# A change to a kernel

A Trainium2 kernel in Tile. Each change is traced through the code before it is run; then its result is given, and at the end why.

## The inputs

From the reference program:

~~~python
D_MODEL = 1024
BATCH = 1
SEQ = 2048
DEPTH = 1
D_MIX = D_MODEL
HG_WIDTH = D_MIX // 2
HG_HEAD_DIM = 128
HG_HEADS = HG_WIDTH // HG_HEAD_DIM
HG_CHUNK = 64
SW_WIDTH = D_MIX - HG_WIDTH
SW_HEAD_DIM = 64
SW_Q_HEADS = SW_WIDTH // SW_HEAD_DIM
SW_KV_HEADS = SW_Q_HEADS // 4
SW_KV_WIDTH = SW_KV_HEADS * SW_HEAD_DIM
WINDOW = 128
ROPE_THETA = 500000.0
ROPE_DIM = SW_HEAD_DIM // 4
DN_ALPHA = (2.0 * DEPTH) ** 0.25
DN_BETA = (8.0 * DEPTH) ** -0.25
LN_EPS = 1e-5
RMS_EPS = 1e-6
IN_SIZES = (HG_WIDTH, HG_WIDTH, HG_WIDTH, HG_WIDTH, SW_WIDTH, SW_KV_WIDTH, SW_KV_WIDTH, SW_WIDTH)
IN_WIDTH = sum(IN_SIZES)
IN_SPLITS = tuple(int(s) for s in np.cumsum(IN_SIZES)[:-1])
_first_inputs = first_inputs
_narrow_inputs = first_inputs
DEPTH_2 = 2
MIX_WIDTH = D_MODEL
BRANCH = MIX_WIDTH // 2
GLA_HEADS = 4
GLA_DK = BRANCH // 2 // GLA_HEADS
GLA_DV = BRANCH // GLA_HEADS
GLA_RANK = 16
GLA_TAU = 16.0
GLA_CHUNK = 64
SGU_GROUPS = 4
SGU_CHUNK = 128
RET_HEADS = 4
CHUNK = 64
def setup_inputs(seed=0):
    out = dict(first_inputs(seed))
    for name, value in second_inputs(seed + 1).items():
        if name != "x":
            out[name + "_2"] = value
    for name, value in third_inputs(seed + 2).items():
        if name != "x":
            out[name + "_3"] = value
    return out
def setup_inputs(seed=0):
    import zlib
    import numpy as np
    out = dict(_drawn_inputs(seed))
    spreads = {}
    factors = {'sinks': 2.676, 'l0_b_a_2': 3.179, 'l0_sgu_ln_b_2': 6.712, 'ml_b_i_3': 8.0}
    for name, (base, spread) in spreads.items():
        noise = np.random.default_rng([zlib.crc32(name.encode()), seed]).standard_normal(out[name].shape)
        drawn = base * np.exp(spread * noise) if base else spread * noise
        out[name] = __import__('jax').numpy.asarray(drawn.astype(out[name].dtype))
    for name, factor in factors.items():
        out[name] = (out[name] * factor).astype(out[name].dtype)
    return out
~~~

## The kernel

This version passes the check below. Parts that the changes do not touch are left out, as marked.

~~~python
from contextlib import ExitStack
import numpy as np
import concourse.bass as bass
import concourse.tile as tile
from concourse import mybir
from concourse._compat import with_exitstack
from concourse.masks import make_identity
F32 = mybir.dt.float32
F32R = mybir.dt.float32r
I32 = mybir.dt.int32
U8 = mybir.dt.uint8
BF16 = mybir.dt.bfloat16
AF = mybir.ActivationFunctionType
ALU = mybir.AluOpType
AX = mybir.AxisListType
PSUM = bass.MemoryType.PSUM
D = 1024
T = 2048
TB = 512
NB = T // TB
NEGB = -1e30
ALPHA1 = float(2.0 ** 0.25)
ALPHA2 = float(4.0 ** 0.25)
RS3 = float(0.375 ** 0.5)
def _r(a, b):
    return np.arange(a, b)
_RET_PERM = np.concatenate([_r(0, 16), _r(32, 48), _r(16, 32), _r(48, 64)])
def _retperm(base):
    return [np.concatenate([base + (2 * g + i) * 64 + _RET_PERM for i in range(2)]) for g in range(2)]
def _grp(base, n):
    return [_r(base + 128 * g, base + 128 * g + 128) for g in range(n)]
# ... lines 32 to 47 left out
def chunks_per_tile(n):
    return 8 if n == 128 else (4 if n == 256 else 2)
def pack_in(w, layer):
    w = np.asarray(w, dtype=np.float32)
    out = []
    for mode, cols in plan(layer):
        s = w[:, cols]
        n = len(cols)
        per = chunks_per_tile(n)
        s = s.reshape(8 // per, per, 128, n).transpose(0, 2, 1, 3).reshape(8 // per, 128, per * n)
        out.append(np.concatenate([s, np.zeros((8 // per, 128, 1024 - per * n), np.float32)], axis=2))
    return np.ascontiguousarray(np.concatenate(out, axis=0))
ORDER = {1: (4, 5, 6, 7, 0, 1, 2, 3), 2: (4, 5, 6, 7, 0, 1, 2, 3), 3: (4, 5, 6, 7, 0, 1, 2, 3), 4: (0, 1, 6, 7, 2, 3, 4, 5)}
def pack_out(w, layer):
    w = np.asarray(w, dtype=np.float32)
    w = w.reshape(8, 128, D)[list(ORDER[layer])]
    s = w.reshape(4, 2, 128, 2, 512).transpose(3, 0, 2, 1, 4).reshape(8, 128, 1024)
    return np.ascontiguousarray(s)
def _const_tables():
# ... lines 67 to 72 left out
    C = np.ones((128, T), f32)
    S = np.zeros((128, T), f32)
# ... lines 75 to 82 left out
    band = np.where((j > tq) & (j <= tq + 128), 0.0, NEGB).astype(f32)
# ... lines 84 to 109 left out
COLS = {}
# ... lines 111 to 116 left out
NCOL = _n
# ... lines 118 to 131 left out
    def put(name, a):
        o, w = COLS[name]
        a = np.asarray(a)
        cols[:a.shape[0], o:o + w] = a.reshape(a.shape[0], w)
# ... lines 136 to 175 left out
    bias = np.where(valid[:, None, :], g["att_rel_bias_3"][0][:, idx].transpose(1, 0, 2), np.float32(NEGB)).astype(f32)
# ... lines 177 to 185 left out
class Build:
    def __init__(self, ctx, tc, I, O, layers=(1, 2, 3, 4), nblk=NB):
        self.tc, self.nc, self.I, self.O = tc, tc.nc, I, O
        self.layers, self.nblk = layers, nblk
        pool = lambda name, bufs, **k: ctx.enter_context(tc.tile_pool(name=name, bufs=bufs, **k))
# ... lines 191 to 201 left out
    def const(self, shape, dt, name):
        return self.c1.tile(shape, dt, tag=name, name=name)
    def u(self, shape=(128, 512), dt=F32):
        return self.up.tile(list(shape), dt, tag="u", name="u")
    def t(self, shape=(128, 512), dt=F32):
        return self.tp.tile(list(shape), dt, tag="t", name="t")
    def g(self, shape=(128, 512)):
        return self.tp.tile(list(shape), F32, tag="g", name="g", bufs=2)
    def hp(self):
        return self.tc.high_priority(offset=2500)
    def later(self, n):
        return self.tc.high_priority(offset=-n)
    def tb(self):
        return self.tp.tile([128, 544], F32, tag="tb", name="tb", bufs=3)
    def pw(self):
        return self.tp.tile([128, 640], F32, tag="pw", name="pw", bufs=3)
    def big(self, i, shape, dt):
        return self.bp.tile(shape, dt, tag=f"big{i}", name="big")
    def s(self, n, tag):
        for w, bufs in ((8, 40), (16, 6), (24, 4), (32, 4), (64, 2)):
            if n <= w:
                return self.sp.tile([128, n], F32, tag=f"s{w}", name=tag, bufs=bufs)
    def acc(self):
        return self.ps_a.tile([128, 512], F32, tag="acc", name="acc")
    def mm(self):
        return self.ps_m.tile([128, 512], F32, tag="mm", name="mm")
    def col(self, name, i=0, n=1, p0=0, p1=128):
        o, w = COLS[name]
        return self.cols[p0:p1, o + i:o + i + n]
    def act(self, out, in_, f, scale=1.0, bias=0.0, accum=None):
        if isinstance(bias, float) and bias != 0.0:
            bias = self.cbias(bias)[:in_.shape[0]]
        if accum is None:
            return self.nc.scalar.activation(out, in_, f, bias=bias, scale=scale)
        return self.nc.scalar.activation(out, in_, f, bias=bias, scale=scale, accum_out=accum)
    def cbias(self, v):
        if v not in self.cb:
            t = self.const([128, 1], F32, f"cb{len(self.cb)}")
            self.nc.vector.memset(t, v)
            self.cb[v] = t
        return self.cb[v]
    def stt(self, out, in0, s, in1, op0, op1):
        return self.nc.vector.scalar_tensor_tensor(out, in0, s, in1, op0, op1)
    def tt(self, out, a, b, op, eng=None):
        return (eng or self.nc.vector).tensor_tensor(out, a, b, op)
    def ts(self, out, a, s1, s2, op0, op1=None, eng=None):
        eng = eng or self.nc.vector
        if op1 is None:
            return eng.tensor_scalar(out, a, s1, None, op0)
        return eng.tensor_scalar(out, a, s1, s2, op0, op1)
    def mmul(self, out, lhsT, rhs, start=True, stop=True):
        return self.nc.tensor.matmul(out, lhsT, rhs, start=start, stop=stop)
    def tr(self, out, in_):
        return self.nc.tensor.transpose(out, in_, self.ident)
    def rstd(self, y, v):
        q = self.s(v.shape[1], "nq")
        self.ts(y.bitcast(I32), v.bitcast(I32), -0.5, 1597463007.0, ALU.mult, ALU.add)
        self.stt(q, y, -0.5, y, ALU.mult, ALU.mult)
        self.tt(q, q, v, ALU.mult)
        self.stt(y, q, 1.5, y, ALU.add, ALU.mult)
        self.stt(q, y, RS3, y, ALU.mult, ALU.mult)
        self.tt(q, q, v, ALU.mult)
        self.stt(q, q, -1.25 / RS3, q, ALU.add, ALU.mult)
        self.stt(y, q, 1.875, y, ALU.add, ALU.mult)
# ... lines 266 to 297 left out
        self.kv = None
# ... lines 299 to 301 left out
        e0, e1, mx = self.s(4, "e0"), self.s(4, "e1"), self.s(4, "e2")
# ... lines 303 to 323 left out
        self.nsk = self.const([128, 8], F32, "nsk")
# ... lines 325 to 351 left out
    def weight(self, src, n=1024, eng=None):
        nc = self.nc
        with self.hp():
            st = self.wst.tile([128, n], F32, tag="wst", name="wst")
            nc.sync.dma_start(st, src[:, 0:n])
            hi = self.whl.tile([128, n], F32R, tag="whi", name="whi")
            lo = self.whl.tile([128, n], F32R, tag="wlo", name="wlo")
            nc.scalar.copy(hi, st)
            self.tt(lo, st, hi.bitcast(F32), ALU.subtract, eng)
        return hi, lo
    def next_w(self, n=1024, eng=None):
        w = self.weight(self.wi[self.wpos], n, eng)
        self.wpos += 1
        return w
    def group(self, ps, w, a, b):
        hi, lo = [x.rearrange("p (k c) -> p k c", k=8) for x in w]
        for k in range(8):
            self.mmul(ps[:, a:b], hi[:, k], self.ah[:, k, a:b], start=(k == 0), stop=False)
            self.mmul(ps[:, a:b], hi[:, k], self.al[:, k, a:b], start=False, stop=False)
            self.mmul(ps[:, a:b], lo[:, k], self.ah[:, k, a:b], start=False, stop=(k == 7))
    def in_b(self):
        ps = self.acc()
        self.group(ps, self.next_w(), 0, TB)
        return ps
    def in_b4(self):
        ps, ws = [], []
        for g in range(4):
            ps.append(self.acc())
            ws.append(self.next_w())
            self.group(ps[g], ws[g], 0, 256)
            if g < 2:
                self.flush()
        for g in range(4):
            self.group(ps[g], ws[g], 256, 512)
        self.flush()
        return ps
    def flush(self):
        if self.pending:
            self.pending.pop(0)()
    def in_a(self, n=512, hook=None):
        per = chunks_per_tile(n)
        acc = [self.acc() for _ in range(4)]
        for j in range(8 // per):
# ... lines 395 to 397 left out
            for t in range(4):
                c = slice(t * 128, t * 128 + 128)
                for i in range(per):
                    k = j * per + i
                    self.mmul(acc[t][:, 0:n], self.ah[:, k, c], hi[:, i], start=(k == 0), stop=False)
                    self.mmul(acc[t][:, 0:n], self.ah[:, k, c], lo[:, i], start=False, stop=False)
                    self.mmul(acc[t][:, 0:n], self.al[:, k, c], hi[:, i], start=False, stop=(k == 7))
            if hook:
                hook(j)
        return acc
    def gate(self, ps, out, half=0.5):
        with self.hp():
            self.act(out, ps, AF.Tanh, scale=half)
            self.stt(out, out, 1.0, ps, ALU.add, ALU.mult)
    def load_x(self, b):
        nc = self.nc
        for t in range(4):
            c = slice(t * 128, t * 128 + 128)
            for i in range(2):
                st = self.u()
                nc.sync.dma_start(st, self.I["xt"][b, t, :, i * 512:i * 512 + 512])
                h = self.ah[:, 4 * i:4 * i + 4, c]
                nc.scalar.copy(h, c4(st))
                self.tt(self.al[:, 4 * i:4 * i + 4, c], c4(st), h.bitcast(F32), ALU.subtract)
    def load_xr(self, b):
        self.xr = self.big(b % 2, [128, 4, D], F32)
        for t in range(4):
            self.nc.sync.dma_start(self.xr[:, t], self.I["xr"][b, t])
    def split_mix(self, p, views, scale):
        nc = self.nc
        ps = self.mm()
        for t in range(4):
            self.tr(ps[:, t * 128:t * 128 + 128], views[t])
        self.act(self.ah[:, p], ps, AF.Copy, scale=scale)
        self.stt(self.al[:, p], ps, scale, self.ah[:, p].bitcast(F32), ALU.mult, ALU.subtract)
    def split_ch(self, p, k):
        m = self.mix[:, (k - 4) * 1024 + 512:(k - 4) * 1024 + 1024]
        self.nc.scalar.copy(self.ah[:, p], m)
        self.tt(self.al[:, p], m, self.ah[:, p].bitcast(F32), ALU.subtract, self.nc.gpsimd)
    def mixv(self, t, k):
        return self.mix[:, t * 1024 + k * 128:t * 1024 + k * 128 + 128]
    def out_proj(self, layer, b, split):
# ... lines 440 to 443 left out
        if layer < 4:
            lng, lnb = [self.u() for _ in range(2)], [self.u() for _ in range(2)]
            for i in range(2):
                nc.sync.dma_start(lng[i], self.I["lnp"][2 * layer - 2:2 * layer - 1, i * 512:i * 512 + 512].partition_broadcast(128))
                nc.sync.dma_start(lnb[i], self.I["lnp"][2 * layer - 1:2 * layer, i * 512:i * 512 + 512].partition_broadcast(128))
        acc = [self.acc() for _ in range(4)]
        for j in range(4):
            hi, lo = self.weight(wo[j])
# ... lines 452 to 455 left out
            for i in range(2):
                for t in range(4):
                    self.out_mm(acc[t], t, 2 * j + i, hi[:, i], lo[:, i])
        sts = []
        for t in range(4):
            x = self.xr[:, t, 0:512]
            self.stt(x, x, alpha, acc[t], ALU.mult, ALU.add)
            if layer < 4:
                st = self.s(12, "bst")
                nc.vector.bn_stats(st[:, 0:6], x)
                sts.append(st)
        ws = []
        acc = [self.acc() for _ in range(4)]
        for j in range(4):
            hi, lo = self.weight(wo[4 + j])
            ws.append((hi.rearrange("p (k c) -> p k c", k=2), lo.rearrange("p (k c) -> p k c", k=2)))
            if j == 0:
                for i in range(2):
                    for t in range(4):
                        self.out_mm(acc[t], t, i, ws[0][0][:, i], ws[0][1][:, i])
        for t in range(4):
            for k in range(2, 8):
                hi, lo = ws[k // 2]
                self.out_mm(acc[t], t, k, hi[:, k % 2], lo[:, k % 2])
                if k == 4 and t > 1 and not last:
                    if t == 2:
# ... lines 482 to 484 left out
            x = self.xr[:, t, 512:1024]
            self.stt(x, x, alpha, acc[t], ALU.mult, ALU.add)
            if layer == 4:
                nc.sync.dma_start(self.O[b * TB + t * 128:b * TB + t * 128 + 128, :], self.xr[:, t])
# ... lines 489 to 495 left out
            if not last and t % 2 == 0:
                nm = self.s(1, "nm")
                self.stt(nm, mv[:, 0:1], -1.0, y, ALU.mult, ALU.mult)
                self.act(x, x, AF.Identity, scale=y, bias=nm)
                continue
            for i in range(2):
# ... lines 502 to 506 left out
        if not last:
            self.pending = [lambda: self.split_x(layer, 2, lng, lnb), lambda: self.split_done(layer, 3)]
            if layer == 3:
                self.pending.append(self.rms_row)
    def rms_row(self):
        ss = self.s(8, "ss8")
        for t in range(4):
            for i in range(2):
                sq = self.t()
                self.act(sq, self.xr[:, t, i * 512:i * 512 + 512], AF.Square, accum=ss[:, 4 * i + t:4 * i + t + 1])
        v = self.s(4, "v4")
        self.tt(v, ss[:, 0:4], ss[:, 4:8], ALU.add)
        self.ts(v, v, 1.0 / D, 1e-6, ALU.mult, ALU.add)
        self.rstd(self.rs[:, 0:4], v)
        self.rms_cols()
    def rms_cols(self):
        self.ts(self.rs[:, 4:8], self.rs[:, 0:4], 0.5, None, ALU.mult)
        self.tt(self.rs[:, 8:12], self.rs[:, 0:4], self.rs[:, 0:4], ALU.mult)
        ps = self.mm()
        for t in range(4):
            self.mmul(ps[:, t * 128:t * 128 + 128], self.rs[:, t:t + 1].to_broadcast([128, 128]), self.ident)
        self.RS = self.u()
        self.nc.scalar.copy(self.RS, ps)
# ... lines 530 to 543 left out
    def split_x(self, layer, t, lng, lnb):
        x = self.xr[:, t]
        c = slice(t * 128, t * 128 + 128)
        for j in range(2):
            ps = self.mm()
            for i in range(4):
                k = 4 * j + i
                self.tr(ps[:, i * 128:i * 128 + 128], x[:, k * 128:k * 128 + 128])
            f = self.t()
            for i in range(4):
                k = 8 * (layer - 1) + 4 * j + i
                o = slice(i * 128, i * 128 + 128)
                self.act(f[:, o], ps[:, o], AF.Identity, scale=self.lgn[:, k:k + 1], bias=self.lbn[:, k:k + 1])
            h = self.ah[:, 4 * j:4 * j + 4, c]
            self.nc.vector.tensor_copy(h, c4(f))
# ... lines 559 to 563 left out
    def split_done(self, layer, t):
        x = self.xr[:, t]
        c = slice(t * 128, t * 128 + 128)
        for j in range(2):
            ps = self.mm()
            for i in range(4):
                k = 4 * j + i
                self.tr(ps[:, i * 128:i * 128 + 128], x[:, k * 128:k * 128 + 128])
            h, l = self.ah[:, 4 * j:4 * j + 4, c], self.al[:, 4 * j:4 * j + 4, c]
            if layer < 3:
# ... lines 574 to 581 left out
    def out_mm(self, ps, t, k, hi, lo):
        c = slice(t * 128, t * 128 + 128)
        self.mmul(ps, self.ah[:, k, c], hi, start=(k == 0), stop=False)
        self.mmul(ps, self.ah[:, k, c], lo, start=False, stop=False)
        self.mmul(ps, self.al[:, k, c], hi, start=False, stop=(k == 7))
    def lconst(self, layer, b):
        n = {1: 1280, 2: 1792, 3: 1024, 4: 1920}[layer]
        t = self.lp.tile([128, 1920], F32, tag="lc", name="lc")
        src = self.I[f"lc{layer}"]
        if layer == 1:
            src = src[b]
        self.nc.sync.dma_start(t[:, 0:n], src)
        return t
# ... lines 595 to 603 left out
        self.act(eN, eP, AF.Exp, scale=-scale)
        self.act(eP, eP, AF.Exp, scale=scale)
        em = self.s(12, "em")
        self.act(em, sm, AF.Exp, scale=scale)
        return eP, eN, em
    def masked(self, ps):
        am = self.am[self.am_i]
        self.am_i ^= 1
        self.nc.vector.copy_predicated(c4(am), self.cmask.unsqueeze(1).to_broadcast([128, 4, 128]), c4(ps))
        return am
    def trans4(self, src):
        ps = self.mm()
        for t in range(4):
            self.tr(ps[:, t * 128:t * 128 + 128], src[:, t * 128:t * 128 + 128])
        out = self.t()
        self.nc.scalar.copy(out, ps)
        return out
    def rms_to_mix(self, ps, h, eps):
        ss = self.s(4, "ss")
        for t in range(4):
            self.act(self.mixv(t, h), ps[:, t * 128:t * 128 + 128], AF.Square, accum=ss[:, t:t + 1])
        v = self.s(4, "v4")
        self.ts(v, ss, 1.0 / 128, eps, ALU.mult, ALU.add)
        y = self.s(4, "y4")
        self.rstd(y, v)
        dst = self.mix.rearrange("p (t c) -> p t c", t=4)[:, :, h * 128:h * 128 + 128]
        self.tt(dst, c4(ps), y.unsqueeze(2).to_broadcast([128, 4, 128]), ALU.mult)
    def gate_mix(self, accs, c0, n=512, half=None):
        for t in range(4):
            g = self.g((128, n))
            self.gate(accs[t][:, 0:n], g, 0.5 if half is None else half[:, t:t + 1])
            m = self.mix[:, t * 1024 + c0:t * 1024 + c0 + n]
            self.tt(m, m, g, ALU.mult, self.nc.gpsimd)
    def v_from(self, accs, scale=None):
        with self.hp():
            for t in range(4):
                if scale is None:
                    self.nc.scalar.copy(self.vb[:, t, :, 0:128], c4(accs[t]))
                else:
                    self.act(self.vb[:, t, :, 0:128], c4(accs[t]), AF.Copy, scale=scale[:, t:t + 1])
    def rope1(self, ps, out, C, S):
        sh = self.t()
        with self.hp():
            self.nc.vector.stream_shuffle(sh, ps, [i + 8 if i < 8 else (i - 8 if i < 16 else i) for i in range(32)])
            self.tt(out, ps, C, ALU.mult)
        self.tt(sh, sh, S, ALU.mult)
        self.tt(out, out, sh, ALU.add)
    def layer1(self, b, lc):
        nc = self.nc
        C, S, band = lc[:, 0:512], lc[:, 512:1024], lc[:, 1024:1280]
        first = self.in_b4()
        kt = self.t()
        self.rope1(first[0], kt, C, S)
        xs = self.big(b % 2, [128, 8, TB], F32R)
        K = []
        for kv in range(2):
            kh, kl = xs[:, 2 * kv], xs[:, 2 * kv + 1]
            self.stack_k(kt, kv, kh, kl)
            K.append((kh, kl))
        if b > 0:
            kp = xs[:, 4:8, 384:512]
            for kv in range(2):
                self.stack_k(self.kpv, kv, kp[:, kv], kp[:, 2 + kv])
            K = [(kh, kl, kp[:, kv], kp[:, 2 + kv]) for kv, (kh, kl) in enumerate(K)]
        nc.gpsimd.tensor_copy(self.kpv, kt[:, 384:512])
        vc = self.t()
        with self.hp():
            nc.scalar.copy(vc, first[1])
        ps = self.mm()
        for t in range(4):
            self.tr(ps[:, t * 128:t * 128 + 128], vc[:, t * 128:t * 128 + 128])
        V = xs[:, 4:8, 0:384]
        self.stack_v(c4(ps), V)
        V = [V[:, t] for t in range(4)]
        if b > 0:
            vp = self.u(dt=F32R)[:, 0:384]
            self.stack_v(self.vpv.unsqueeze(1), vp.unsqueeze(1))
            V.append(vp)
        nc.vector.tensor_copy(self.vpv, ps[:, 384:512])
        swa = self.swa(b, 0, [self.stack_q(first[2 + g], C, S) for g in range(2)], K[0], V, band)
        sg = self.mix.rearrange("p (t c) -> p t c", t=4)[:, :, 0:512]
        fs = [sg[:, :, h * 128:h * 128 + 128] for h in range(4)]
        for h in range(4):
            ps = self.in_b()
            with self.hp():
                self.act(fs[h], c4(ps), AF.Sigmoid)
                self.ts(fs[h], fs[h], self.oml[:, h:h + 1], self.lb[:, h:h + 1], ALU.mult, ALU.add)
            if h:
                next(swa)
        qs = []
        for g in range(2):
            qs.append(self.stack_q(self.in_b(), C, S))
            next(swa)
        swa = self.swa(b, 1, qs, K[1], V, band)
        self.v_from(self.in_a(hook=lambda j: next(swa) if j else None))
        kds = []
        for h in range(4):
            kd = self.u()
            self.ts(c4(kd), fs[h], -1.0, 1.0, ALU.mult, ALU.add)
            kds.append(kd)
        self.act(sg, sg, AF.Ln)
        qs = []
        for h in range(4):
            s = self.u()
            self.gate(self.in_b(), s)
            qs.append(s)
            if h < 2:
                next(swa)
        self.load_xr(b)
        for h in range(4):
            self.hgrn_head(h, kds[h], fs[h], qs[h])
        for c in range(4):
            g = self.g()
            self.gate(self.in_b(), g)
            m = self.mix[:, c * 1024 + 512:c * 1024 + 1024]
            self.tt(m, m, g, ALU.mult, nc.gpsimd)
        def split(p):
            k = ORDER[1][p]
            if k < 4:
                self.split_mix(p, [self.mixv(t, k) for t in range(4)], self.half["hgw"][:, k:k + 1])
            else:
                self.split_ch(p, k)
        split, hook = self.early(split)
        self.gate_mix(self.in_a(hook=hook), 0)
        return split
    def early(self, split):
        done = set()
        def once(p):
            if p not in done:
                done.add(p)
                split(p)
        def hook(j):
            if j in (1, 2):
                once(2 * j - 2)
                once(2 * j - 1)
        return once, hook
    def stack_k(self, k, kv, kh, kl):
        src = k[64 * kv:64 * kv + 64]
        for r in (slice(0, 64), slice(64, 128)):
            self.nc.scalar.copy(kh[r], src)
        for r in (slice(0, 64), slice(64, 128)):
            self.tt(kl[r], src, kh[64 * kv:64 * kv + 64].bitcast(F32), ALU.subtract)
    def stack_v(self, src, V):
        for kv in range(2):
            v = V[:, :, 192 * kv:192 * kv + 192].rearrange("p t (w d) -> p t w d", w=3)
            x = src[:, :, 64 * kv:64 * kv + 64]
            self.act(v[:, :, 0:3:2], x.unsqueeze(2).to_broadcast([128, V.shape[1], 2, 64]), AF.Copy, scale=0.5)
            self.stt(v[:, :, 1], x, 0.5, v[:, :, 0].bitcast(F32), ALU.mult, ALU.subtract)
    def stack_q(self, ps, C, S):
        q = self.t()
        self.rope1(ps, q, C, S)
        out = []
        for i in range(2):
            r, o = slice(64 * i, 64 * i + 64), slice(64 - 64 * i, 128 - 64 * i)
            x = self.u(dt=F32R)
            self.nc.scalar.copy(x[r], q[r])
            self.tt(x[o], q[r], x[r].bitcast(F32), ALU.subtract)
            out.append((x, r))
        return out
    def swa(self, b, kv, qs, K, V, band):
        heads = qs[0] + qs[1]
        nxt = self.swa_scores(b, 0, kv, heads, K, band)
        yield
        for t in range(4):
            cur = nxt
            if t < 3:
                nxt = self.swa_scores(b, t + 1, kv, heads, K, band)
            self.swa_out(b, t, kv, cur, V)
            yield
    def swa_scores(self, b, t, kv, heads, K, band):
        nc = self.nc
        off = 128 if b == 0 and t == 0 else 0
        c = slice(t * 128, t * 128 + 128)
        nm, den = self.s(4, "nm"), self.s(4, "den")
        pm = []
        for i in range(2):
            ps = self.mm()
            p = self.t()
            for j in range(2):
                x, r = heads[2 * i + j]
                o = 256 * j
                parts = [(o, K[0][:, (t - 1) * 128:(t + 1) * 128], K[1][:, (t - 1) * 128:(t + 1) * 128])] if t else [(o + 128, K[0][:, 0:128], K[1][:, 0:128])]
                if t == 0 and b > 0:
                    parts.append((o, K[2], K[3]))
                for o1, kh, kl in parts:
                    dst = ps[:, o1:o1 + kh.shape[1]]
                    self.mmul(dst, x[:, c], kh, start=True, stop=False)
                    self.mmul(dst, x[r, c], kl[r], start=False, stop=True)
                h = 4 * kv + 2 * i + j
                nc.vector.tensor_tensor_reduce(out=p[:, o + off:o + 256], in0=ps[:, o + off:o + 256], in1=band[:, off:256], scale=-0.125,
                                               scalar=self.nsk[:, h:h + 1], op0=ALU.add, op1=ALU.min, accum_out=nm[:, 2 * i + j:2 * i + j + 1])
            pm.append(p)
        es = self.s(4, "es")
        self.tt(es, self.col("sinks", 4 * kv, 4), nm, ALU.add)
        self.act(es, es, AF.Exp)
        for j in range(4):
            o = 256 * (j % 2)
            p = pm[j // 2][:, o + off:o + 256]
            self.act(p, p, AF.Exp, scale=-1.0, bias=nm[:, j:j + 1], accum=den[:, j:j + 1])
        self.tt(den, den, es, ALU.add)
        nc.vector.reciprocal(den, den)
        for j in range(4):
            o = 256 * (j % 2)
            p = pm[j // 2][:, o + off:o + 256]
            self.act(p, p, AF.Copy, scale=den[:, j:j + 1])
        return pm
    def swa_out(self, b, t, kv, pm, V):
        nc = self.nc
        kks = [1] if b == 0 and t == 0 else [0, 1]
        pT = {}
        for kk in kks:
            ps = self.mm()
            for n, j in enumerate((0, 2, 1, 3)):
                o = 256 * (j % 2) + 128 * kk
                self.tr(ps[:, n * 128:n * 128 + 128], pm[j // 2][:, o:o + 128])
            hi, lo = self.u(dt=F32R), self.u(dt=F32R)
            nc.scalar.copy(hi, ps)
            self.tt(lo, ps, hi.bitcast(F32), ALU.subtract)
            pT[kk] = hi, lo
        ps = self.mm()
        for i in range(2):
            o = 256 * i
            for kk in kks:
                v = V[t if kk else t - 1][:, 192 * kv + 64 * i:192 * kv + 64 * i + 128]
                for n in range(2):
                    self.mmul(ps[:, o:o + 256], v, pT[kk][n][:, o:o + 256], start=(kk == kks[0] and n == 0), stop=(kk == 1 and n == 1))
        m = self.mix.rearrange("p (c w) -> p c w", c=4)[:, 2 * kv:2 * kv + 2, 512 + 128 * t:640 + 128 * t]
        for i in range(2):
            r, o = slice(64 * i, 64 * i + 64), slice(64 - 64 * i, 128 - 64 * i)
            pv = ps[:, 256 * i:256 * i + 256].rearrange("p (c w) -> p c w", c=2)
            nc.scalar.copy(m[r], pv[o])
            self.tt(m[r], m[r], pv[r], ALU.add)
    def hgrn_head(self, h, kd, lf, qs):
        nc = self.nc
        G = self.t()
        for t in range(4):
# ... lines 840 to 843 left out
        ps = self.mm()
# ... lines 845 to 858 left out
        S = self.S1[:, h]
# ... lines 860 to 879 left out
    def layer2(self, b, lc):
# ... lines 881 to 884 left out
        def proj(ps):
            x = self.u()
            with self.hp():
                nc.scalar.copy(x, ps)
            qk.append(x)
        for ps in self.in_b4():
            proj(ps)
        lrt = self.s(64, "lrt").rearrange("p (t r) -> p t r", t=4)
        for t, ps in enumerate(self.in_a(272)):
# ... lines 894 to 896 left out
        ps = self.mm()
        for t in range(4):
            self.tr(ps[0:16, t * 128:t * 128 + 128], lrt[:, t])
        alr = self.t((96, 512), F32R)
        wa = self.t((96, 256), F32R)
# ... lines 902 to 909 left out
        for g in range(2):
            ps = self.mm()
            self.mmul(ps, wa[:, g * 128:g * 128 + 128], alr)
            ba = self.col("b_a", g)
            self.act(x4[:, g], ps, AF.Abs, bias=ba)
            self.ts(x4[:, 2 + g], ps, ba, 0.0, ALU.add, ALU.min)
        self.act(x4[:, 0:2], x4[:, 0:2], AF.Exp, scale=-1.0)
        self.act(x4[:, 0:2], x4[:, 0:2], AF.Ln, bias=1.0)
        Gs = []
        for g in range(2):
            self.tt(x4[:, g], x4[:, 2 + g], x4[:, g], ALU.subtract)
            nc.vector.tensor_tensor_scan(x4[:, 2 + g], self.rst, x4[:, g], 0.0, ALU.mult, ALU.add)
            Gs.append(x4[:, 2 + g])
        ems = []
        for g in range(2):
            eP, eN, em = self.decays(Gs[g], 1.0 / 16)
            self.stt(qk[g], qk[g], 0.125, eP, ALU.mult, ALU.mult)
            self.tt(qk[2 + g], qk[2 + g], eN, ALU.mult, nc.gpsimd)
            ems.append(em)
        for t, ps in enumerate(self.in_a(256)):
            with self.hp():
# ... lines 931 to 934 left out
        for t, ps in enumerate(self.in_a()):
            s = self.u()
            with self.hp():
                self.act(s, ps, AF.Gelu_apprx_tanh)
            svs.append(s)
        us = []
        for t, ps in enumerate(self.in_a()):
            s = self.u()
            with self.hp():
                self.act(s, ps, AF.Gelu_apprx_tanh)
            us.append(s)
        sps = []
        mv, v, y = self.s(32, "mv32"), self.s(16, "v16"), self.s(16, "y16")
# ... lines 948 to 964 left out
        for t, ps in enumerate(self.in_a()):
# ... lines 966 to 976 left out
        def split(p):
            k = ORDER[2][p]
            sc = self.half["glag"][:, k:k + 1] if k < 4 else 0.5
            self.split_mix(p, [self.mixv(t, k) for t in range(4)], sc)
# ... lines 981 to 983 left out
    def pair_heads(self, g, qd, kd, S, em, finish, coef=None):
        ams = []
        for i in range(2):
            r = slice(64 * i, 64 * i + 64)
            ps = self.mm()
            for t in range(4):
                c = slice(t * 128, t * 128 + 128)
                self.mmul(ps[:, c], kd[r, c], qd[r, c])
            ams.append(self.masked(ps))
        kT = self.trans4(kd)
        inc = self.mm()
# ... lines 995 to 1014 left out
    def ret_tables(self, b):
# ... lines 1016 to 1027 left out
        for c in (c1, c2, c3):
            self.stt(ang, k, -c, ang, ALU.mult, ALU.add)
        self.ts(ang, ang, 3.1415925, -3.1415925, ALU.min, ALU.max)
        C, S = self.u(), self.u()
        self.act(C, ang, AF.Abs)
        self.act(C, C, AF.Sin, scale=-1.0, bias=float(np.pi / 2))
        self.act(S, ang, AF.Sin, scale=self.col("sgn"))
        return C, S
    def layer3(self, b, lc):
# ... lines 1037 to 1040 left out
        C, S = self.ret_tables(b)
        qk = []
        perm = [(i + 16) % 32 for i in range(32)]
        for i in range(4):
# ... lines 1045 to 1052 left out
            self.tt(c4(s), c4(s), gt[:, i // 2, i % 2].unsqueeze(1).to_broadcast([128, 4, 128]), ALU.mult)
            qk.append(s)
        self.v_from(self.in_a())
        for g in range(2):
            self.pair_heads(g, qk[g], qk[2 + g], self.S3[:, g], None, self.groupnorm_to_mix, coef=self.col("cg", g))
        pl = []
        for g in range(4):
# ... lines 1060 to 1066 left out
            for l in range(g + 1):
                d = 1 << l
                start = 16 - ((2 << g) - (2 << l))
                cur = self.tb()
                self.tt(cur[:, start:528], prev[:, start:528], prev[:, start - d:528 - d], ALU.add, nc.gpsimd if l == 0 else None)
                prev = cur
            w = 2 << g
            out = self.u()
            self.stt(out, prev[:, 16:528], 1.0 / w, pb[:, 16:528], ALU.mult, ALU.subtract)
            if b == 0:
                e = self.s(16, "e16")
                self.tt(e, prev[:, 16:32], self.col("cinv", 16 * g, 16), ALU.mult)
                self.tt(out[:, 0:16], e, pb[:, 16:32], ALU.subtract)
            pl.append(out)
        for g in range(4):
            gd = self.g()
# ... lines 1083 to 1086 left out
        def split(p):
            k = ORDER[3][p]
            if k < 4:
                self.split_mix(p, [self.mixv(t, k) for t in range(4)], self.half["retg"][:, k:k + 1])
            else:
                self.split_ch(p, k)
# ... lines 1093 to 1109 left out
    def layer4(self, b, lc):
# ... lines 1111 to 1141 left out
        for t, ps in enumerate(self.in_a(264)):
# ... lines 1143 to 1146 left out
        ps = self.mm()
        for t in range(4):
            self.tr(ps[0:36, t * 128:t * 128 + 128], self.ift[:, t])
        gps = ps
        xd = self.dp.tile([4, 128, D], F32, tag="xd", name="xd")
# ... lines 1152 to 1154 left out
        kv = self.kv = self.big(b % 2, [128, 8, TB], F32R)
# ... lines 1156 to 1158 left out
        for t, ps in enumerate(self.in_a()):
# ... lines 1160 to 1166 left out
            self.ts(sst, sst, rs2[:, t:t + 1], 64e-6, ALU.mult, ALU.add)
            qks.append(qk)
        def qk_out(j):
            if j != 1:
# ... lines 1171 to 1178 left out
            for g in range(4):
                ps2 = self.mm()
                for t in range(4):
                    self.tr(ps2[:, t * 128:t * 128 + 128], qks[t][:, g * 128:g * 128 + 128])
                for i in range(2):
                    r, o = slice(64 * i, 64 * i + 64), slice(64 - 64 * i, 128 - 64 * i)
# ... lines 1185 to 1193 left out
        for t, ps in enumerate(self.in_a(256, hook=qk_out)):
# ... lines 1195 to 1200 left out
        gt = self.ml_gates(gps)
        band = self.band(b, qh, ql, (old, kv), near, far)
        self.v_from(self.in_a(hook=lambda j: next(band)), rs)
        for h in range(4):
            q = self.conv4(h, self.in_b(), RS)
            next(band)
            k = self.conv4(4 + h, self.in_b(), RS)
            next(band)
            next(band)
            self.ml_head(h, q, k, gt)
        self.xr = self.big(1 - b % 2, [128, 4, D], F32)
# ... lines 1212 to 1225 left out
        for i2 in range(2):
            ps = self.mm()
            for t in (2 * i2, 2 * i2 + 1):
                for i in range(2):
                    o = (t % 2) * 256 + i * 128
                    self.tr(ps[:, o:o + 128], cv[i][:, t * 128:t * 128 + 128])
                st = self.s(6, "st6")
                lnp.append(ps[:, (t % 2) * 256:(t % 2) * 256 + 256])
                nc.vector.bn_stats(st, lnp[t])
                nc.vector.bn_aggr(mv[:, 2 * t:2 * t + 2], st)
# ... lines 1236 to 1248 left out
        for t in range(4):
            th = self.g() if t < 2 else self.t()
            with self.hp():
                self.act(th, accs[t], AF.Tanh, scale=hrs[:, t:t + 1])
            ths.append(th)
        ss = self.s(16, "ss16")
        for t in range(4):
# ... lines 1256 to 1266 left out
        def split(p):
            k = ORDER[4][p]
            if k < 2:
                m = self.bandv(k)
                nc.scalar.copy(halves(self.ah[:, p]), m)
                self.tt(halves(self.al[:, p]), m, halves(self.ah[:, p].bitcast(F32)), ALU.subtract, nc.gpsimd)
            else:
                self.split_mix(p, [self.mixv(t, k) for t in range(4)], self.half["mlg"][:, k - 2:k - 1] if k < 6 else 0.25)
        split, hook = self.early(split)
        self.gate_mix(self.in_a(hook=hook), 256, half=hrs)
        return split
    def bandv(self, c):
        return self.mix.rearrange("p (t w) -> p t w", t=4)[:, 2 * c:2 * c + 2, 0:256]
    def band(self, b, qh, ql, kv, near, far):
        units = [(h, tp) for h in range(4) for tp in range(2)]
        nxt = self.band_scores(b, *units[0], qh, ql, kv, near, far)
        for i, (h, tp) in enumerate(units):
            cur = nxt
            if i + 1 < len(units):
                nxt = self.band_scores(b, *units[i + 1], qh, ql, kv, near, far)
            yield
            self.band_out(b, h, tp, cur, kv)
            yield
    def band_scores(self, b, h, tp, qh, ql, kv, near, far):
        nc = self.nc
        r = slice(64 * (h % 2), 64 * (h % 2) + 64)
        shared = None
        probs = []
        for i in range(2):
            t = 2 * tp + i
            c = slice(t * 128, t * 128 + 128)
            w0 = max(0, 4 - t) * 128 if b == 0 else 0
            n0 = max(w0, 384)
            p = self.pw()
            m = self.s(3, "m3")
            mx = 3e38
            parts = [(n0, 640, near[:, h, n0 - 384:256], m[:, 0:1])]
            if w0 < 384:
                parts.append((w0, 384, far[:, w0:384], m[:, 1:2]))
            for a, e, bias, acc in parts:
                k0, k1 = t + a // 128, t + e // 128
                if k0 < 4 < k1:
                    left, right = max(4 - k0, 2), max(k1 - 4, 2)
                    ps = self.mm()
                    runs = [(0, 0, 4 - left, left), (left * 128, 1, 0, right)]
                    o = (left - (4 - k0)) * 128
                else:
                    if a >= 384:
                        shared = shared or (self.mm(), [0])
                        ps, o = shared[0], shared[1][0]
                        shared[1][0] += 256
                    else:
                        ps, o = self.mm(), 0
                    runs = [(o, k0 // 4, k0 % 4, k1 - k0)]
                for at, side, k, n in runs:
                    key = kv[side][:, h, k * 128:(k + n) * 128]
                    dst = ps[:, at:at + n * 128]
                    self.mmul(dst, qh[h][:, c], key, start=True, stop=False)
                    self.mmul(dst, ql[h // 2][r, c], key[r], start=False, stop=True)
                nc.vector.tensor_tensor_reduce(out=p[:, a:e], in0=ps[:, o:o + e - a], in1=bias, scale=-1.0, scalar=mx, op0=ALU.add, op1=ALU.min, accum_out=acc)
                mx = acc
            d = m[:, 2:3]
            self.act(p[:, w0:640], p[:, w0:640], AF.Exp, scale=-1.0, bias=mx, accum=d)
            nc.vector.reciprocal(d, d)
            self.act(p[:, w0:640], p[:, w0:640], AF.Copy, scale=d)
            probs.append(p)
        return probs
    def band_out(self, b, h, tp, probs, kv):
        nc = self.nc
        t0 = 2 * tp
        lo = 4 if b == 0 else t0 + 1
        both = list(range(lo, t0 + 5))
        one = ([] if b == 0 else [(t0, 0)]) + [(t0 + 5, 1)]
        val = lambda k: kv[k // 4][:, 4 + k % 4, h * 128:h * 128 + 128]
        blk = lambda k, i: probs[i][:, (k - t0 - i) * 128:(k - t0 - i) * 128 + 128]
        def turned(blocks):
            ps = self.mm()
            for n, (k, i) in enumerate(blocks):
                self.tr(ps[:, n * 128:n * 128 + 128], blk(k, i))
            return ps[:, 0:128 * len(blocks)]
        full = []
        for a in range(0, len(both), 2):
            ks = both[a:a + 2]
            ps = turned([(k, i) for k in ks for i in range(2)])
            hi, lw = [self.t((128, ps.shape[1]), F32R) for _ in range(2)]
            nc.scalar.copy(hi, ps)
            self.tt(lw, ps, hi.bitcast(F32), ALU.subtract)
            full += [(val(k), x[:, n * 256:n * 256 + 256]) for n, k in enumerate(ks) for x in (hi, lw)]
            if a == 0:
                ps = turned(one)
                e = self.t((128, ps.shape[1]))
                nc.scalar.copy(e, ps)
        o = self.mm()
        for n, (v, x) in enumerate(full):
            self.mmul(o[:, 0:256], v, x, start=(n == 0), stop=(n == len(full) - 1))
            if n == 0:
                for j, (k, i) in enumerate(one):
                    self.mmul(o[:, i * 128:i * 128 + 128], val(k).bitcast(F32), e[:, j * 128:j * 128 + 128], start=False, stop=False)
        r, q = slice(64 * (h % 2), 64 * (h % 2) + 64), slice(64 - 64 * (h % 2), 128 - 64 * (h % 2))
        m = self.mix[:, (2 * (h // 2) + tp) * 1024:(2 * (h // 2) + tp) * 1024 + 256]
        nc.scalar.copy(m[r], o[q, 0:256])
        self.tt(m[r], m[r], o[r, 0:256], ALU.add)
# ... lines 1369 to 1381 left out
        self.act(th, o, AF.Tanh, scale=0.5)
        self.stt(o, th, 1.0, o, ALU.add, ALU.mult)
        return o
    def ml_gates(self, ps):
        nc = self.nc
        ip, lf, az = self.t((4, 512)), self.t((4, 512)), self.t((4, 512))
        bi, bf = self.col("bif", 0, 1, 0, 4), self.col("bif", 0, 1, 32, 36)
        self.act(ip, ps[0:4], AF.Identity, bias=bi)
        self.act(az, ps[32:36], AF.Abs, bias=bf)
        self.ts(lf, ps[32:36], bf, 0.0, ALU.add, ALU.min)
        self.act(az, az, AF.Exp, scale=-1.0)
        self.act(az, az, AF.Ln, bias=1.0)
        self.tt(lf, lf, az, ALU.subtract)
        bc, m = self.t((4, 512)), self.t((4, 512))
# ... lines 1396 to 1401 left out
        R = self.t()
        nc.gpsimd.memset(R, 0.0)
        bcast = lambda a: a.unsqueeze(2).to_broadcast([4, 4, 128])
        M = az
# ... lines 1406 to 1423 left out
        ps = self.mm()
# ... lines 1425 to 1427 left out
        ps = self.mm()
        for t in range(4):
            self.tr(ps[:, t * 128:t * 128 + 128], R[:, t * 128:t * 128 + 128])
        tok = self.s(64, "tok")
        nc.vector.tensor_copy(tok.rearrange("p (t k h) -> p t k h", t=4, k=4), ps.rearrange("p (t k w) -> p t k w", t=4, k=4)[:, :, :, 0:4])
# ... lines 1433 to 1435 left out
    def ml_head(self, h, q, k, gt):
# ... lines 1437 to 1439 left out
        ps = self.mm()
        self.mmul(ps, self.sel[:, h:h + 1].to_broadcast([64, 128]), nM)
        D = self.t()
        self.tt(c4(D), c4(ps), self.amask.unsqueeze(1).to_broadcast([128, 4, 128]), ALU.add)
        for t in range(4):
            c = slice(t * 128, t * 128 + 128)
            self.act(D[:, c], D[:, c], AF.Exp, bias=tok[:, t, 0, h:h + 1])
        ps = self.mm()
        for t in range(4):
# ... lines 1449 to 1451 left out
        ps = self.mm()
        for t in range(4):
            self.tr(ps[:, t * 128:t * 128 + 128], k[:, t * 128:t * 128 + 128])
        kw = self.t()
        self.stt(c4(kw), c4(ps), 2.0 * kc, tok[:, :, 2, h:h + 1].to_broadcast([128, 4, 128]), ALU.mult, ALU.mult)
# ... lines 1457 to 1482 left out
    def run(self):
        self.setup()
        for b in range(self.nblk):
            self.load_x(b)
            if 1 not in self.layers:
                self.load_xr(b)
            for l in self.layers:
                self.wi = self.I[f"wi{l}"]
                self.wpos = 0
                lc = self.lconst(l, b)
                split = {1: self.layer1, 2: self.layer2, 3: self.layer3, 4: self.layer4}[l](b, lc)
                self.out_proj(l, b, split)
def halves(ap):
    return ap.rearrange("p (a b) -> p a b", a=2)
def c4(ap):
    return ap.rearrange("p (a b) -> p a b", a=4)
@with_exitstack
def tile_kernel(ctx: ExitStack, tc: tile.TileContext, I, O, layers=(1, 2, 3, 4), nblk=NB):
    Build(ctx, tc, I, O, layers, nblk).run()
def kernel(**inputs):
# ... lines 1503 to 1506 left out
    feeds, I = {}, {}
    for name, a in arrays.items():
        feeds[f"in_{name}_dram"] = a
        I[name] = nc.dram_tensor(f"in_{name}_dram", a.shape, mybir.dt.from_np(a.dtype), kind="ExternalInput").ap()
    O = nc.dram_tensor("out_0_dram", (T, D), F32, kind="ExternalOutput").ap()
# ... lines 1512 to 1516 left out
~~~

## The check

Each version is built for the chip and then run in the instruction-level simulator with its race detector on. The run must end, and the outputs must be finite and agree with the reference within bounds. A version can fail by a data race, a semaphore race, a deadlock, NaN or inf, wrong values, a read of memory that it has not written, or a refusal by the build. The simulator fills memory that was never written with NaN and refuses most reads of bytes that still belong to an earlier tile. Tile gives a tile its slot at its first write; tiles of one tag take their slots in the order in which the code first writes them, while other ready work may be reordered; a deadlock over slots is found when the kernel is built.

## Change 1, to the kernel above

~~~diff
--- before.py
+++ after.py
@@ -789,6 +789,8 @@
                     dst = ps[:, o1:o1 + kh.shape[1]]
                     self.mmul(dst, x[:, c], kh, start=True, stop=False)
                     self.mmul(dst, x[r, c], kl[r], start=False, stop=True)
+            for j in range(2):
+                o = 256 * j
                 h = 4 * kv + 2 * i + j
                 nc.vector.tensor_tensor_reduce(out=p[:, o + off:o + 256], in0=ps[:, o + off:o + 256], in1=band[:, off:256], scale=-0.125,
                                                scalar=self.nsk[:, h:h + 1], op0=ALU.add, op1=ALU.min, accum_out=nm[:, 2 * i + j:2 * i + j + 1])
~~~

### Trace

1. The diff has one hunk, in `swa_scores`.
 - It inserts `for j in range(2):` and `o = 256 * j` after the matmul loop. The lines `h = ...` and `tensor_tensor_reduce` move from the end of each trip of the first `j` loop into a second `j` loop.
 - It touches the PSUM tile `ps` (tag "mm", [128, 512] fp32, 2048 bytes per partition, one bank), the SBUF tile `p` (tag "t"), `nm` (tag "s8"), `band` and `self.nsk`.
 - No instruction, tile or explicit semaphore is added or removed.

2. Do the indices in the new loop match the old ones? The new lines sit at the indent of the first `for j`, inside `for i in range(2)`. The moved lines keep their indent and become the body of the new loop. `pm.append(p)` stays at the `i` level.
 - kv=0, i=0: j=0 gives o=0, h=0, `nm[:, 0:1]`. j=1 gives o=256, h=1, `nm[:, 1:2]`.
 - kv=1, i=1: j=0 gives o=0, h=6, `nm[:, 2:3]`. j=1 gives o=256, h=7, `nm[:, 3:4]`.
 - The reduce does not use `x`, `r`, `parts` or `dst`, so their leftover j=1 values are harmless. `o` is recomputed, so it is not stuck at 256.

3. Is every column that the reduce reads written first?
 - b=0, t=0: off=128. `parts` is `(o + 128, ...)` with width 128, so j=0 writes 128:256 and j=1 writes 384:512. The reduces read `ps[:, o + off:o + 256]`, which is 128:256 and 384:512.
 - b=0, t=1: off=0. Keys 0:256 go to columns 0:256 and 256:512, and the same ranges are read.
 - b=3, t=0: off=0. j=0 writes 128:256, then 0:128 from `K[2], K[3]`. j=1 writes 384:512, then 256:384. The reads of 0:256 and 256:512 are fully covered.
 - b=3, t=3: keys 256:512, width 256, the same columns as for t=1.
 Coverage is complete on each trip.

4. Does j=1's `start=True` damage j=0's finished result, which is now read later? The Trainium skill, PSUM — Partial Sum Buffer, states that a first matmul clears the written-bits over the whole bank but leaves the data, and that unwritten bytes of the region stay readable by VectorE. It warns about two groups open at once in one bank.
 - TensorE order for b>0, t=0 is start/stop on 128:256, start/stop on 0:128, start/stop on 384:512, start/stop on 256:384.
 - Each pair is `start=True, stop=False` followed directly by `start=False, stop=True` on the same `dst`. No group is open when the next begins.
 - The second matmul of a pair finds the bits that its own first matmul set, and adds. It contracts over 64 rows but its output is the same 128 partitions.
 - The same page says matmuls start and complete in program order. After the later starts, columns 0:256 have clear bits and intact sums, and no matmul targets them again before the read.

5. Can a VectorE read meet a TensorE write in this bank? Previously reduce j=0 lay between the two heads' matmuls, and Tile had to hold j=1's matmuls behind it, since Tile serialises accesses by two engines to one bank within a tile. Now all matmuls into `ps` precede both reads in the code. Reduce j=0 has a data dependency on the j=0 matmuls and a same-bank dependency on the j=1 matmuls. Reduce j=1 depends on the j=1 matmuls directly. Both reduces are on VectorE and write disjoint columns of `p` and `nm`. The next writer of this slot waits for the tile's release, which follows both reduces.

6. Row tiles: `x[r, c], kl[r]` uses rows 0:64 for j=0 and 64:128 for j=1, because `heads[2 * i + j]` carries `r = slice(64 * j, ...)`. The removed wait is that of j=1's first matmul on reduce j=0, which also kept the two half-row matmuls apart. The Trainium skill, PSUM — Partial Sum Buffer, warns that two TensorE writes from different row tiles of one tiling mode into one bank collide. Are such writes now neighbours?
 - The sequence is full(j0), half 0:64 (j0), full(j1), half 64:128 (j1).
 - `self.mmul(dst, x[:, c], kh, start=True, stop=False)` uses all 128 rows and stands between the two half-row matmuls. It occupies the rows of both halves.
 - Each adjacent pair is therefore full and half, overlapping in rows. No two disjoint row tiles are adjacent.
 - The Trainium skill does not say outright whether a full-row matmul fences the two halves, so a small doubt stays here.

7. Slots: the first write of `p` is still reduce j=0, and so is the first write of `nm`. The order of first writes within tags "t", "s8" and "mm" is as before: `ps` then `p` for i=0, then `ps` then `p` for i=1. Reduce j=0 now also waits on `heads[2 * i + 1]`, already written by `stack_q` before `swa` starts. No new tile is held, so no slot cycle forms. Pool depths in `__init__` are left out.

8. No certain fault was found. Values, coverage, accumulation and slot order are unchanged. The riskiest new access is the half-row matmul `x[r, c], kl[r]` of j=1 into the bank that j=0's half-row matmul wrote, now without a VectorE read between them. The full-row `start=True` matmul of j=1 lies between them and should close it. A bank conflict is the only remaining possibility. The version is expected to pass.

Verdict before the run: it passes the check (chance of passing: 85 in 100).

### Result

The version failed with a data race.

~~~text
PsumBankConflict: PSUM bank conflict (core 0): PE WRITE(mm_553) and the earlier PE WRITE(mm_553) both use PSUM bank 7, partitions 0-31, and nothing orders them: the earlier instruction is PE instruction #246 and engine PE is only synchronized with PE instructions through #220. PSUM collision: two Tensor Engine matmuls from different row tiles (stationary operands at SBUF partitions 0 and 64, tiling mode 64x128) write the same PSUM bank quadrant (partitions 0-127 and 0-127) without ordering. The PE array runs different row tiles of one tiling mode concurrently; on trn2 this is NRT error 1004 (PSUM_COLLISION) at 4 or more fp32 columns per matmul and silently wrong sums at 1-2 columns.
Prior Instruction I-556 :  PE Matmult out=[dt.float32@mm_553_set+128:[[512, 128], [1, 128]]] in=[dt.float32r@big_439_set+512:[[4096, 64], [1, 128]], dt.float32r@u_467_set:[[512, 64], [1, 128]]] start_tensor_calc=False stop_tensor_calc=True tile_size=(64, 128) tile_position=(0, 0) 
Current Instruction I-558 :  PE Matmult out=[dt.float32@mm_553_set+384:[[512, 128], [1, 128]]] in=[dt.float32r@big_439_set+262656:[[4096, 64], [1, 128]], dt.float32r@u_470_set+32768:[[512, 64], [1, 128]]] start_tensor_calc=False stop_tensor_calc=True tile_size=(64, 128) tile_position=(64, 0)  update:S[PE_49]+=4
~~~

## Trying a fix

The message pairs two low-half matmuls, `x[r, c]` with `kl[r]`, writing mm_553 in bank 7. I-556 is head j=0 at column 128, tile_position (0, 0); I-558 is head j=1 at column 384, tile_position (64, 0). These are b=0, t=0 columns, o + 128. The earlier one is PE instruction #246, while PE is synchronized only through #220. Before the change, j=1's matmuls waited for j=0's reduce, which had waited for j=0's matmuls. The inserted second `for j in range(2):` removed that wait; the full-row matmul between them, which step 6 trusted, supplies no ordering that the detector credits. A repair needs a wait or separate banks. A PSUM tile per head keeps both matmul sets before the reduces. In `band_scores`, both writers of `shared` use the same `r`, so it needs no mending.

~~~diff
--- before.py
+++ after.py
@@ -778,5 +778,5 @@
         pm = []
         for i in range(2):
-            ps = self.mm()
+            ps = [self.mm() for _ in range(2)]
             p = self.t()
             for j in range(2):
@@ -787,5 +787,5 @@
                     parts.append((o, K[2], K[3]))
                 for o1, kh, kl in parts:
-                    dst = ps[:, o1:o1 + kh.shape[1]]
+                    dst = ps[j][:, o1:o1 + kh.shape[1]]
                     self.mmul(dst, x[:, c], kh, start=True, stop=False)
                     self.mmul(dst, x[r, c], kl[r], start=False, stop=True)
@@ -793,5 +793,5 @@
                 o = 256 * j
                 h = 4 * kv + 2 * i + j
-                nc.vector.tensor_tensor_reduce(out=p[:, o + off:o + 256], in0=ps[:, o + off:o + 256], in1=band[:, off:256], scale=-0.125,
+                nc.vector.tensor_tensor_reduce(out=p[:, o + off:o + 256], in0=ps[j][:, o + off:o + 256], in1=band[:, off:256], scale=-0.125,
                                                scalar=self.nsk[:, h:h + 1], op0=ALU.add, op1=ALU.min, accum_out=nm[:, 2 * i + j:2 * i + j + 1])
             pm.append(p)
~~~

Each live PSUM tile has its own bank, so the two row tiles no longer share one, and slot reuse waits for the reduce that read the earlier matmuls. Columns and values stay the same. Each `swa_scores` call now takes four "mm" tiles, two held together. `band_scores` already holds `shared` beside a far tile, so two slots exist. The remaining risk is a slot deadlock in unprinted code, which seems small. Chance of passing: 93 in 100.

The patched version passed the check.

The patched version passed, which confirms that one bank per head removes the conflict and that no slot deadlock or wrong value follows; it was not run on a chip. The patch cures the fault and keeps both reduces after all matmuls. It gives up bank sharing: each head's tile uses at most 256 of its 512 columns. "A repair needs a wait or separate banks" is too narrow: matmuls that all use the same row tile may also share a bank without a wait, since queue order is enough except across row tiles.

## Why change 1 failed

The rule comes from the Trainium skill, PSUM — Partial Sum Buffer: different row tiles may not access one bank at the same time, and software must synchronise them. In the earlier kernel, reduce j=0 stood between the two heads' matmuls, and Tile's same-bank order between VectorE and TensorE supplied the wait.

On a chip (not run), an overlap of the two would give error 1004 at 128 columns.

The trace in hindsight. Step 6 found the right pair and the removed wait, then set it aside with "No two disjoint row tiles are adjacent." Adjacency was the step's own criterion. The rule it cited asks for synchronisation between row tiles that share a bank, and after the move nothing that the detector credits made j=1's half-row matmul wait for j=0's to complete.

The step called the full-row matmul's role as a fence "a small doubt", and step 8 turned it into "should close it". A fence was assumed where no rule gave one.

The printed code showed the fault: `stack_q` sets `r` from its `i`, both heads write one `self.mm()` tile, and the only instruction of another engine touching that bank between them was the reduce that moved. Step 8's "No certain fault was found" was therefore wrong under this check. The indices and columns in steps 2 and 3 hold, and the patched version, which keeps them, passed.

To carry over. When a PSUM read is moved out from between matmuls that write one bank, list the row range of each matmul's operands. If two of one tiling mode use different row tiles, look for a remaining wait between them or separate PSUM tiles, and do not count a full-row matmul in between as that wait.
